# A change to a kernel

A Trainium2 kernel in raw Bass. Each change is traced through the code before it is run; then its result is given, and at the end why.

## The inputs

From the reference program:

~~~python
D_MODEL = 1024
BATCH = 1
SEQ = 512
DEPTH = 2
D_MIX = D_MODEL
RET_HEADS = 8
RET_DK = 64
RET_DV = 64
RET_CHUNK = 128
ROPE_BASE = 10000.0
NSA_HEADS = 8
NSA_KV_HEADS = 2
NSA_GROUP = NSA_HEADS // NSA_KV_HEADS
NSA_DH = 64
CMP_BLOCK = 32
CMP_STRIDE = 16
CMP_HIDDEN = 4 * NSA_DH
SLC_BLOCK = 64
SLC_TOPN = 16
WINDOW = 512
Q_BLOCK = 128
D_FF = 2816
CONV_WIDTH = 3
RMS_EPS = 1e-6
SEL_FORCE = 1e3
NEG_INF = -1e30
IN_SPLITS = (RET_HEADS * RET_DK, RET_HEADS * RET_DK, RET_HEADS * RET_DV, RET_HEADS * RET_DV, NSA_HEADS * NSA_DH, 6 * NSA_KV_HEADS * NSA_DH, 3 * NSA_HEADS)
IN_COLS = 2 * RET_HEADS * RET_DK + 2 * RET_HEADS * RET_DV + NSA_HEADS * NSA_DH + 6 * NSA_KV_HEADS * NSA_DH + 3 * NSA_HEADS
kernel_name = 'hybrid_retnet_nsa_convffn_sandwich'
_drawn_inputs = setup_inputs
def setup_inputs(seed: int = 0) -> dict:
    key = jax.random.key(seed)
    ks = jax.random.split(key, 24)
    nrm = lambda k, shape, s: jax.random.normal(k, shape, jnp.float32) * s
    gain = lambda k: 1.0 + 0.05 * jax.random.normal(k, (DEPTH, D_MODEL), jnp.float32)
    L = CMP_BLOCK * NSA_DH
    return {
        'x': nrm(ks[0], (BATCH, SEQ, D_MODEL), 1.0),
        'ln_mix_pre': gain(ks[1]),
        'ln_mix_post': gain(ks[2]),
        'ln_ffn_pre': gain(ks[3]),
        'ln_ffn_post': gain(ks[4]),
        'w_in': nrm(ks[5], (DEPTH, D_MODEL, IN_COLS), D_MODEL ** -0.5),
        'w_out': nrm(ks[6], (DEPTH, D_MIX, D_MODEL), D_MIX ** -0.5),
        'cmp_k_pos': nrm(ks[7], (DEPTH, CMP_BLOCK, NSA_DH), 0.1),
        'cmp_k_w1': nrm(ks[8], (DEPTH, L, CMP_HIDDEN), L ** -0.5),
        'cmp_k_b1': nrm(ks[9], (DEPTH, CMP_HIDDEN), 0.01),
        'cmp_k_w2': nrm(ks[10], (DEPTH, CMP_HIDDEN, NSA_DH), CMP_HIDDEN ** -0.5),
        'cmp_k_b2': nrm(ks[11], (DEPTH, NSA_DH), 0.01),
        'cmp_v_pos': nrm(ks[12], (DEPTH, CMP_BLOCK, NSA_DH), 0.1),
        'cmp_v_w1': nrm(ks[13], (DEPTH, L, CMP_HIDDEN), L ** -0.5),
        'cmp_v_b1': nrm(ks[14], (DEPTH, CMP_HIDDEN), 0.01),
        'cmp_v_w2': nrm(ks[15], (DEPTH, CMP_HIDDEN, NSA_DH), CMP_HIDDEN ** -0.5),
        'cmp_v_b2': nrm(ks[16], (DEPTH, NSA_DH), 0.01),
        'ffn_w_up': nrm(ks[17], (DEPTH, D_MODEL, 2 * D_FF), D_MODEL ** -0.5),
        'ffn_conv_w': nrm(ks[18], (DEPTH, CONV_WIDTH, 2 * D_FF), CONV_WIDTH ** -0.5),
        'ffn_conv_b': nrm(ks[19], (DEPTH, 2 * D_FF), 0.01),
        'ffn_w_down': nrm(ks[20], (DEPTH, D_FF, D_MODEL), D_FF ** -0.5),
    }
def setup_inputs(seed=0):
    import zlib
    import numpy as np
    out = dict(_drawn_inputs(seed))
    spreads = {}
    factors = {'cmp_k_pos': 6.716,
     'cmp_k_b1': 64.0,
     'cmp_k_b2': 64.0,
     'cmp_v_b1': 8.0,
     'cmp_v_b2': 4.471,
     'ffn_conv_b': 4.197}
    for name, (base, spread) in spreads.items():
        noise = np.random.default_rng([zlib.crc32(name.encode()), seed]).standard_normal(out[name].shape)
        drawn = base * np.exp(spread * noise) if base else spread * noise
        out[name] = jnp.asarray(drawn.astype(out[name].dtype))
    for name, factor in factors.items():
        out[name] = (out[name] * factor).astype(out[name].dtype)
    return out
~~~

## The kernel

This version passes the check below. Parts that the changes do not touch are left out, as marked.

~~~python
from contextlib import ExitStack
import numpy as np
import concourse.bass as bass
from concourse import mybir
F32 = mybir.dt.float32
F32R = mybir.dt.float32r
BF16 = mybir.dt.bfloat16
ACT = mybir.ActivationFunctionType
ALU = mybir.AluOpType
AXX = mybir.AxisListType.X
P = 128
DEPTH, SEQ, D = 2, 512, 1024
T = SEQ // P
KD = D // P
RH, DK = 8, 64
NH, NKV, DH = 8, 2, 64
G = NH // NKV
CB, CS = 32, 16
NC = (SEQ - CB) // CS + 1
NCP = 32
HID = 4 * DH
FF = 2816
KF = FF // P
EPS = 1e-6
NEG = -1e30
# ... lines 26 to 32 stand in the diff
RING = 6
QUAD = 4
C_T = 0
C_TV = C_T + 16
NTV = 2 * NKV * DH + 3 * NH
C_MIX = C_TV + 4
MIXED = [("f", 0), ("f", 1), ("k", 0), ("k", 1), ("k", 2), ("f", 2), ("k", 3), ("f", 3), ("v", 0), ("v", 1), ("f", 4),
         ("v", 2), ("v", 3), ("f", 5), ("f", 6), ("f", 7)]
C_AT = {what: C_MIX + n for n, what in enumerate(MIXED)}
C_WO = C_MIX + len(MIXED)
C_UP = C_WO + 8
# ... lines 44 to 55 left out
NCONST = O_II + P // 2
Q_POS = 0
Q_B1 = Q_POS + 2 * 16
Q_W2 = Q_B1 + 4
Q_B2K = Q_W2 + 4 * DH
Q_CV = Q_B2K + 2
NPAR = Q_CV + 2 * KF * 4
MIDDLE = [("turn", 0), ("first", 0), ("score", 0), ("second", 0), ("zb", 0), ("out", 0),
          ("turn", 1), ("first", 1), ("score", 1), ("norm", 0), ("second", 1), ("zb", 1), ("out", 1), ("k", 0),
          ("turn", 2), ("k", 1), ("first", 2), ("score", 2), ("norm", 1), ("k", 2), ("second", 2), ("out", 2),
          ("k", 3), ("keep", 2), ("turn", 3), ("first", 3), ("hidden", 0), ("score", 3), ("norm", 2), ("second", 3),
# ... lines 67 to 73 stand in the diff
        def sb(name, shape, dt=F32, stack=ctx):
            return stack.enter_context(nc.sbuf_tensor(name, shape, dt))
        sems = {}
        def sem(name, per_layer, start=0):
            s = ctx.enter_context(nc.semaphore(name))
            sems[name] = (s, per_layer, start)
            return s
        def upto(s, layer, count):
            per, start = next((n, f) for q, n, f in sems.values() if q is s)
            assert count + start > 0, s
            return layer * per + (count + start)
# ... lines 85 to 89 left out
        act_hi = sb("act_hi", [P, KD, SEQ], F32R)
        act_lo = sb("act_lo", [P, KD, SEQ], F32R)
# ... lines 92 to 95 left out
        with ExitStack() as keys:
            KH = sb("KH", [P, 2 * NKV, SEQ], F32R, keys)
            KL = sb("KL", [P, 2 * NKV, SEQ], F32R, keys)
# ... lines 99 to 120 left out
        VS = sb("VS", [P, T, 2 * NKV, 2 * DH], F32R)
        KcH = sb("KcH", [P, NKV * NCP], F32R)
        KcL = sb("KcL", [P, NKV * NCP], F32R)
        VcS = sb("VcS", [NCP, NKV, 2 * DH], F32R)
        kcf = sb("kcf", [DH, NKV * NCP])
        vcf = sb("vcf", [NCP, NKV, DH])
        with ExitStack() as mixer:
            qr = sb("qr", [P, T, RH * DK], F32, mixer)
            with ExitStack() as ret:
# ... lines 130 to 145 left out
                zf = sb("zf", [P, 16, NKV, NCP], F32, ret)
                zs = sb("zs", [P, 16, 2, NKV * NCP], F32R, ret)
                hraw = sb("hraw", [P, HID], F32, ret)
                hid = sb("hid", [P, 2, 2, NKV * NCP], F32, ret)
# ... lines 150 to 153 left out
            QS = sb("QS", [P, NH, SEQ], F32R, mixer)
            E = sb("E", [P, EB, G, SEQ], F32, mixer)
            cE = sb("cE", [P, NKV, T * G, NCP], F32, mixer)
        with ExitStack() as ffn:
            gff = sb("gff", [P, KF, SEQ], F32, ffn)
            cv = sb("cv", [P, 2, 2, SEQ], F32, ffn)
            g_hi = sb("g_hi", [P, 2, SEQ], F32R, ffn)
            g_lo = sb("g_lo", [P, 2, SEQ], F32R, ffn)
# ... lines 162 to 227 left out
        head_sum = sem("head_sum", 4)
        y_step = sem("y_step", 8)
        y_turned = sem("y_turned", 4)
        y_h = sem("y_h", 4)
        y_l = sem("y_l", 4)
        k_h = sem("k_h", 8)
        k_l = sem("k_l", 8)
        q_h = sem("q_h", 8)
        q_l = sem("q_l", 8)
        cs_done = sem("cs_done", 2)
# ... lines 238 to 253 stand in the diff
        s_done = sem("s_done", len(JOBS))
        m_step = sem("m_step", len(JOBS))
        e_done = sem("e_done", G * NU)
        rec_done = sem("rec_done", 2 * NU)
        p_scaled = sem("p_scaled", G * NU)
        NI = T * NKV + 2 * NKV * T * (T + 1) // 2
        pt_done = sem("pt_done", NI)
        pth = sem("pth", NI)
        ptl = sem("ptl", NI)
        pv_done = sem("pv_done", NI)
        oa_done = sem("oa_done", T * NKV)
        of_done = sem("of_done", 2 * T * NKV)
        oh_done = sem("oh_done", T * NKV)
        ol_done = sem("ol_done", T * NKV)
        wo_done = sem("wo_done", 6)
        cv0 = sem("cv0", 2 * KF)
        cv_step = sem("cv_step", 4 * KF, start=AHEAD)
        gelu_done = sem("gelu_done", KF)
        g_ready = sem("g_ready", KF)
        gh = sem("gh", KF)
# ... lines 274 to 294 stand in the diff
            at = len(ITEMS)
            ITEMS += [(n, n // 2, j) for j in range(i + 1)]
            if b == 1:
                ITEMS.append((None, n // 2, 0))
            UNIT_ITEMS.append(range(at, len(ITEMS)))
        assert len(ITEMS) == NI
        FIRST_OF_V = {v: min(k for k, it in enumerate(ITEMS) if it[1] == v) for v in range(T * NKV)}
        LAST_OF_V = {v: max(k for k, it in enumerate(ITEMS) if it[1] == v) for v in range(T * NKV)}
        last_turn = lambda n: max(k for k, it in enumerate(ITEMS) if it[0] == n)
        E_AT, E_AFTER, last_user, slot, room = [], [], {}, -1, 0
        for n, (i, g, b) in enumerate(UNITS):
            width = P * (i + 1)
            if room < width or 2 * width > SEQ:
                slot, room, after = (slot + 1) % EB, SEQ, last_user.get((slot + 1) % EB)
            E_AT.append((slot, SEQ - room))
# ... lines 310 to 322 stand in the diff
                              if JOBS[z][1] < 2 * p + 2 <= JOBS[z][1] + JOBS[z][2]]
        RS_RET = lambda n: 2 * n
        START, MID, TURN = 0, 1, 2
        tau_of = lambda kind, layer: 2 * layer + kind
        LAST = NTAU - 1
        pairs = lambda *whats: [(what, t) for t in range(T) for what in whats]
        START_ACT = [("sp", 0), ("w", 0), ("act", 0), ("sp", 1), ("w", 1), ("sp", 2), ("act", 1), ("w", 2), ("sp", 3),
                     ("act", 2), ("w", 3), ("act", 3)]
        START_POOL = [("pre", 0), ("pre", 1), ("pre", 2), ("pre", 3)]
        START_DVE = [("h", 0), ("w", 0), ("lo", 0), ("h", 1), ("w", 1), ("lo", 1), ("h", 2), ("w", 2), ("lo", 2),
# ... lines 333 to 357 left out
        SQ_AT, RS_AT, XS_AT, XC_AT = {}, {}, {}, {}
# ... lines 359 to 392 left out
        def _(sp):
# ... lines 394 to 413 left out
            for l in range(DEPTH):
# ... lines 415 to 420 left out
                for c in range(C_TV, C_WO + 6):
                    load(l, c)
                sp.wait_ge(s_done, upto(s_done, l, len(JOBS)))
                sp.dma_start(g_all[:].rearrange("p a d -> p (a d)"),
                             gains[l:l + 1, :].broadcast_to([P, 4 * D])).then_inc(gains_loaded, 16)
                for c in range(C_WO + 6, NCH):
# ... lines 427 to 439 left out
        def _(pool):
# ... lines 441 to 478 left out
            for l in range(DEPTH):
                for c in range(4, C_MIX):
                    split_lo(l, c)
                for c in range(C_MIX, C_WO):
                    split_lo(l, c)
                    if c in RET_NORM_AFTER:
                        n = RET_NORM_AFTER[c]
                        pool.wait_ge(head_sum, upto(head_sum, l, n + 1))
                        if n:
                            pool.wait_ge(y_step, upto(y_step, l, 2 * n))
                            pool.wait_ge(hr_step, upto(hr_step, l, RS_RET(n)))
                        inv_root_heads(l, n)
                def scale(n, p):
                    i, g, b = UNITS[n]
# ... lines 493 to 505 left out
                def out_rest(v):
                    i, g = query_tile(v)
                    dst = (slice(None), slice(4 + 2 * g, 6 + 2 * g), slice(i * P, (i + 1) * P))
                    pool.wait_ge(oh_done, upto(oh_done, l, v + 1))
                    nc.gpsimd.tensor_tensor(act_lo[dst], o_f[:], r32(act_hi[dst]), ALU.subtract).then_inc(ol_done, 1)
                pool.wait_ge(inv_ready, upto(inv_ready, l, 1))
                for n, p in PAIRS[:EARLY // 2]:
                    scale(n, p)
                split_lo(l, C_WO)
                for k in range(NI + 4):
                    if k in WO_CHUNK_AT:
                        split_lo(l, WO_CHUNK_AT[k])
# ... lines 518 to 521 left out
                for c in range(C_WO + 6, C_UP):
# ... lines 523 to 528 left out
        def _(act):
# ... lines 530 to 533 left out
            def square(tau, what, t, out, src):
                at = SQ_AT[tau, what, t]
                if at > 1:
                    act.wait_ge(sq_done, at - 1)
# ... lines 538 to 545 left out
            def branch_done(layer, tau, half, t):
                if tau % 2 and half == 0 and t:
                    act.wait_ge(wo_done, upto(wo_done, layer, HALF_0.index(t) + 1))
                elif tau % 2 and half == 0:
                    chunk_used(act, layer, C_WO + 3)
                elif tau % 2:
                    tile_done(act, layer, wo_done, 1, t, C_WO + 7)
# ... lines 553 to 583 left out
            for l in range(DEPTH):
# ... lines 585 to 630 left out
                def keys_first(f):
                    chunk_used(act, l, C_AT["f", f])
                    for g in range(NKV):
                        for half in range(2):
                            nc.scalar.activation(KH[half * DH:(half + 1) * DH, 2 * (f - 2) + g, :],
                                                 bank[g * DH:(g + 1) * DH, F_BANK[f], :], ACT.Copy).then_inc(k_h, 1)
                def queries_first(f):
                    chunk_used(act, l, C_AT["f", f])
                    for m in range(2):
                        nc.scalar.activation(QS[m * DH:(m + 1) * DH, 2 * (f - 4) + m, :],
                                             bank[m * DH:(m + 1) * DH, F_BANK[f], :], ACT.Copy, scale=-SM)\
                            .then_inc(q_h, 1)
                act.wait_ge(par_loaded, upto(par_loaded, l, 32))
                for what, n in MIDDLE:
# ... lines 645 to 652 left out
                    if what == "keep":
                        (keys_first if n < 4 else queries_first)(n)
# ... lines 655 to 658 left out
                def compressed_keys():
                    act.wait_ge(kc_done, upto(kc_done, l, 1))
                    nc.scalar.activation(kcf[:], bank[0:DH, 0, 0:NKV * NCP], ACT.Identity,
                                         bias=par[0:DH, Q_B2K:Q_B2K + 1]).then_inc(kc_f, 1)
                    act.wait_ge(kc_f, upto(kc_f, l, 1))
                    for half in range(2):
                        nc.scalar.activation(KcH[half * DH:(half + 1) * DH, :], kcf[:], ACT.Copy).then_inc(kc_h, 1)
                def compressed_values():
                    act.wait_ge(vc_f, upto(vc_f, l, 1))
                    nc.scalar.activation(VcS[:, :, 0:DH], vcf[:], ACT.Copy).then_inc(vc_h, 1)
                def exps(z):
                    n, first, count = JOBS[z]
                    slot, col = E_AT[n]
                    width = P * (UNITS[n][0] + 1)
                    act.wait_ge(m_step, upto(m_step, l, z + 1))
                    if E_AFTER[n] is not None:
                        act.wait_ge(pt_done, upto(pt_done, l, last_turn(E_AFTER[n]) + 1))
                    if n >= SB:
                        act.wait_ge(rec_done, upto(rec_done, l, PAIR_NO[n - SB, (first + count - 1) // 2] + 1))
                    for q in range(count):
                        r = first + q
                        nc.scalar.activation(E[:, slot, r, col:col + width], bank[:, S_BANK(z), q * width:(q + 1) * width],
                                             ACT.Exp, bias=s_bias[:, n % SB, r:r + 1], scale=-1.0,
                                             accum_out=s_sum[:, n % SB, r:r + 1]).then_inc(e_done, 1)
                def y_round(n):
                    act.wait_ge(y_turned, upto(y_turned, l, n + 1))
                    nc.scalar.activation(act_hi[:, 0:4, n * P:(n + 1) * P],
                                         bank[:, 0, :].rearrange("p (k c) -> p k c", k=4), ACT.Copy).then_inc(y_h, 1)
# ... lines 687 to 702 stand in the diff
                    if k == 0:
                        act.wait_ge(y_step, upto(y_step, l, 8))
                    if k >= 2:
                        act.wait_ge(pv_done, upto(pv_done, l, k - 1))
                    nc.scalar.activation(pt_h[0:rows, k % 2, :], bank[0:rows, PT_BANK(k), :], ACT.Copy)\
                        .then_inc(pth, 1)
                def out_first(v):
                    act.wait_ge(pv_done, upto(pv_done, l, LAST_OF_V[v] + 1))
                    if v:
                        act.wait_ge(of_done, upto(of_done, l, 2 * v))
                    nc.scalar.activation(o_a[:], bank[0:DH, O_BANK(v), :], ACT.Copy).then_inc(oa_done, 1)
                def out_round(v):
                    i, g = query_tile(v)
                    act.wait_ge(of_done, upto(of_done, l, 2 * v + 2))
                    nc.scalar.activation(act_hi[:, 4 + 2 * g:6 + 2 * g, i * P:(i + 1) * P], o_f[:], ACT.Copy)\
                        .then_inc(oh_done, 1)
                for k in range(NI + 4):
                    if k + 1 in WO_CHUNK_AT:
                        hi(l, WO_CHUNK_AT[k + 1])
                    if k < NI:
                        p_round(k)
                    for g in range(NKV):
                        if k == CMP_AT[g] + 1:
                            act.wait_ge(c_step, upto(c_step, l, 7 * g + 3))
# ... lines 727 to 734 stand in the diff
                        out_first(ITEMS[k - 3][1])
                    if k - 4 in LAST_OF_V.values():
                        out_round(ITEMS[k - 4][1])
                for c in range(C_WO + 6, C_UP):
                    hi(l, c)
                transition(l, tau_of(MID, l))
                def conv_first(it, p, s, first=False):
                    chunk_used(act, l, C_UP + it * QUAD + 2 * p + s)
                    if l or first is False:
                        act.wait_ge(g_ready, l * KF + it * 2)
# ... lines 745 to 769 left out
                for k in range(2, KF):
                    chunk_used(act, l, C_DN - 1 + max(k - 1 - KD + 2, 0) if k >= 2 + KD else C_DN - 1)
# ... lines 772 to 776 left out
        def _(dve):
# ... lines 778 to 833 left out
            for l in range(DEPTH):
                dve.wait_ge(tables_loaded, 16)
                def rotate(m, dst, t, b):
                    at = 16 * m + 4 * t
# ... lines 838 to 846 left out
                    dve.wait_ge(rot_step, upto(rot_step, l, at))
# ... lines 848 to 851 left out
                    dve.wait_ge(rot_step, upto(rot_step, l, at + 3))
# ... lines 853 to 892 left out
                def states(n):
# ... lines 894 to 901 left out
                    at = 3 * n - 2
                    dve.wait_ge(state_step, upto(state_step, l, at))
# ... lines 904 to 907 left out
                    dve.wait_ge(state_step, upto(state_step, l, at + 2))
# ... lines 909 to 915 left out
                def gate_out(n):
                    dve.wait_ge(osq_ready, upto(osq_ready, l, n + 1))
                    nc.vector.tensor_tensor(bank[:, 6, :], bank[:, 6, :], sg[:, n, :], ALU.mult).then_inc(y_step, 1)
                def outputs(n):
                    dve.wait_ge(hr_step, upto(hr_step, l, RS_RET(n) + 2))
                    dve.wait_ge(y_step, upto(y_step, l, 2 * n + 1))
                    nc.vector.tensor_tensor(qr[:, n, :].rearrange("p (h e) -> p h e", h=RH),
                                            bank[:, 6, :].rearrange("p (h e) -> p h e", h=RH),
                                            head_rstd[:].unsqueeze(2).broadcast_to([P, RH, DK]), ALU.mult)\
                        .then_inc(y_step, 1)
                def z_build(s):
# ... lines 927 to 931 left out
                    for half in range(2):
                        rows = slice(half * DH, (half + 1) * DH)
                        for g in range(NKV):
# ... lines 935 to 944 left out
                def keys_rest(f):
                    dve.wait_ge(k_h, upto(k_h, l, 4 * (f - 1)))
                    for g in range(NKV):
                        for half in range(2):
                            rows = slice(half * DH, (half + 1) * DH)
                            minus(KL[rows, 2 * (f - 2) + g, :], bank[g * DH:(g + 1) * DH, F_BANK[f], :],
                                  r32(KH[rows, 2 * (f - 2) + g, :])).then_inc(k_l, 1)
                def queries_rest(f):
                    dve.wait_ge(q_h, upto(q_h, l, 2 * (f - 3)))
                    for m in range(2):
                        nc.vector.scalar_tensor_tensor(
                            out=QS[(1 - m) * DH:(2 - m) * DH, 2 * (f - 4) + m, :],
                            in0=bank[m * DH:(m + 1) * DH, F_BANK[f], :], scalar=-SM,
                            in1=r32(QS[m * DH:(m + 1) * DH, 2 * (f - 4) + m, :]), op0=ALU.mult, op1=ALU.subtract)\
                            .then_inc(q_l, 1)
                dve.wait_ge(par_loaded, upto(par_loaded, l, 32))
                for what, n in MIDDLE:
# ... lines 962 to 975 left out
                    if what == "keep":
                        (keys_rest if n < 4 else queries_rest)(n)
# ... lines 978 to 985 left out
                def compressed_rests():
                    dve.wait_ge(vc_done, upto(vc_done, l, 1))
                    nc.vector.tensor_tensor(vcf[:], bank[0:NCP, 4, 0:NKV * DH]
                                            .rearrange("p (g d) -> p g d", g=NKV),
                                            b2v[:].unsqueeze(1).broadcast_to([NCP, NKV, DH]), ALU.add)\
# ... lines 991 to 994 left out
                def compressed_values_rest():
                    dve.wait_ge(vc_h, upto(vc_h, l, 1))
                    minus(VcS[:, :, DH:2 * DH], vcf[:], r32(VcS[:, :, 0:DH])).then_inc(vc_l, 1)
                def minima(z):
                    n, first, count = JOBS[z]
                    width = P * (UNITS[n][0] + 1)
# ... lines 1001 to 1003 left out
                    nc.vector.tensor_reduce(out=s_bias[:, n % SB, first:first + count],
                                            in_=bank[:, S_BANK(z), 0:count * width]
# ... lines 1006 to 1008 left out
                def y_rest(n):
                    dve.wait_ge(y_h, upto(y_h, l, n + 1))
                    minus(act_lo[:, 0:4, n * P:(n + 1) * P], bank[:, 0, :].rearrange("p (k c) -> p k c", k=4),
                          r32(act_hi[:, 0:4, n * P:(n + 1) * P])).then_inc(y_l, 1)
                def compressed_first(g):
                    at, b = 7 * g, CMP_BANK[g]
                    rows = bank[:, b, :].rearrange("p (r c) -> p r c", c=NCP)
                    stat = c_stat[:, g * 16:g * 16 + 16]
                    dve.wait_ge(cs_done, upto(cs_done, l, g + 1))
                    nc.vector.tensor_reduce(out=stat, in_=rows, axis=AXX, op=ALU.min).then_inc(c_step, 1)
                    dve.wait_ge(c_step, upto(c_step, l, at + 1))
                    nc.vector.tensor_scalar(stat, stat, -NEG_GUARD, None, ALU.min).then_inc(c_step, 1)
                    dve.wait_ge(c_step, upto(c_step, l, at + 2))
                    nc.vector.tensor_tensor(cE[:, g], rows, stat.unsqueeze(2).broadcast_to([P, 16, NCP]),
# ... lines 1023 to 1036 stand in the diff
                    minus(pt_l[0:rows, k % 2, :], bank[0:rows, PT_BANK(k), :], r32(pt_h[0:rows, k % 2, :]))\
                        .then_inc(ptl, 1)
                def out_sum(v):
                    i, g = query_tile(v)
                    dve.wait_ge(oa_done, upto(oa_done, l, v + 1))
                    if v:
                        dve.wait_ge(ol_done, upto(ol_done, l, v))
                    for m in range(2):
                        view = lambda ap: ap.rearrange("p (a b c) -> p a b c", a=2, b=2)[:, :, m, :]
                        nc.vector.tensor_tensor(o_f[m * DH:(m + 1) * DH, :, :],
                                                view(bank[DH:P, O_BANK(v), :]), view(o_a[:]), ALU.add)\
                            .then_inc(of_done, 1)
                def compressed_step(g, n):
                    at = 7 * g
                    rec = c_rec[:, g * 16:g * 16 + 16]
                    if n == 2:
                        dve.wait_ge(c_exp, upto(c_exp, l, g + 1))
                        nc.vector.reduce_sum(rec, cE[:, g], AXX).then_inc(c_step, 1)
                    if n == 3:
                        dve.wait_ge(c_step, upto(c_step, l, at + 4))
                        nc.vector.scalar_tensor_tensor(
                            out=rec.rearrange("p (t r) -> p t r", t=T), in0=rec.rearrange("p (t r) -> p t r", t=T),
                            scalar=1e-30,
                            in1=gate_inv[:].rearrange("p t (g r b) -> p g t r b", g=NKV, b=3)[:, g, :, :, 0],
                            op0=ALU.max, op1=ALU.mult).then_inc(c_step, 1)
                    if n == 4:
                        dve.wait_ge(c_step, upto(c_step, l, at + 5))
                        nc.vector.reciprocal(rec, rec).then_inc(c_step, 1)
                    if n == 5:
                        dve.wait_ge(c_step, upto(c_step, l, at + 6))
                        nc.vector.tensor_tensor(cE[:, g], cE[:, g], rec.unsqueeze(2).broadcast_to([P, T * G, NCP]),
                                                ALU.mult).then_inc(c_step, 1)
                for k in range(NI + 3):
                    if k < NI:
                        p_rest(k)
                    if k == CMP_AT[1]:
                        compressed_first(1)
                    for g in range(NKV):
# ... lines 1075 to 1082 stand in the diff
                        out_sum(ITEMS[k - 3][1])
                dve.wait_ge(gains_loaded, upto(gains_loaded, l, 16))
                transition(tau_of(MID, l), g_all[:, 0, :], g_all[:, 1, :])
                taps = par[:, Q_CV:Q_CV + 8 * KF].rearrange("p (n q) -> p n q", q=4)
                def ff_rest(k):
                    dve.wait_ge(gh, upto(gh, l, k + 1))
                    minus(ff_lo(k), gff[:, k, :], r32(ff_hi(k))).then_inc(gl, 1)
                def conv_step(it, first=False):
                    for p in range(2):
                        for s in range(2):
                            col = it * 2 + (s * KF + p)
# ... lines 1094 to 1096 left out
                            nc.vector.scalar_tensor_tensor(
                                out=y[:, 1:SEQ], in0=u[:, 0:SEQ - 1], scalar=taps[:, col:col + 1, 1],
                                in1=y[:, 1:SEQ], op0=ALU.mult, op1=ALU.add).then_inc(cv_step, 1)
                            dve.wait_ge(cv_step, l * (4 * KF) + it * 8 + (4 * p + 2 * s + 1 + AHEAD))
                            nc.vector.scalar_tensor_tensor(
                                out=y[:, 2:SEQ], in0=u[:, 0:SEQ - 2], scalar=taps[:, col:col + 1, 0],
                                in1=y[:, 2:SEQ], op0=ALU.mult, op1=ALU.add).then_inc(cv_step, 1)
# ... lines 1104 to 1117 left out
        def _(pe):
# ... lines 1119 to 1135 left out
            def token_block(layer, first, width, b0, done, before, order=BY_CHUNK, turns={}):
                for c, t in order:
# ... lines 1138 to 1141 left out
                    for kk in range(2):
# ... lines 1143 to 1147 left out
                        for n, (a, b) in enumerate(passes(rows, w)):
                            last = mm(bank[:, b0 + t, 0:width], a, b, start=(k == 0 and n == 0),
                                      stop=(k == KD - 1 and n == 2))
# ... lines 1151 to 1154 left out
            def feature_tile(layer, f, ks):
                c = C_AT["f", f]
                s = slot_of(layer, c)
                arrived(layer, c)
                for k in ks:
                    cols = slice(k * P, (k + 1) * P)
                    for n, (a, v) in enumerate(passes((w_hi[:, s, cols], w_lo[:, s, cols]),
                                                      (act_hi[:, k, :], act_lo[:, k, :]))):
                        last = mm(bank[:, F_BANK[f], :], a, v, start=(k == 0 and n == 0),
                                  stop=(k == KD - 1 and n == 2))
                if k == KD - 1:
                    last.then_inc(w_used, 1)
            pe.wait_ge(masks_loaded, 16)
            pe.wait_ge(const_cast, 3)
            for l in range(DEPTH):
# ... lines 1170 to 1217 left out
                def ret_out(n):
# ... lines 1219 to 1229 left out
                    if n:
                        pe.wait_ge(y_step, upto(y_step, l, 2 * n))
# ... lines 1232 to 1261 left out
                for what, n in MIDDLE:
# ... lines 1263 to 1274 left out
                    if what == "first":
# ... lines 1276 to 1281 left out
                        feature_tile(l, n, range(0, 4))
                    if what == "second":
                        feature_tile(l, n, range(4, KD))
                def second_layer():
                    pe.wait_ge(hid_ready, upto(hid_ready, l, 4))
                    w2 = par[:, Q_W2:Q_B2K].rearrange("p (s m d) -> p s m d", s=2, m=2)
                    for m in range(2):
                        last = mm(bank[0:DH, 0, 0:NKV * NCP], w2[:, 0, m, :], hid[:, 0, m, :],
                                  start=(m == 0), stop=(m == 1))
                    last.then_inc(kc_done, 1)
                    pe.wait_ge(q_l, upto(q_l, l, 2))
                    for g in range(NKV):
# ... lines 1294 to 1298 left out
                def job_scores(z):
                    n, first, count = JOBS[z]
                    i, g, b = UNITS[n]
# ... lines 1302 to 1308 left out
                    pe.wait_ge(q_l, upto(q_l, l, 2 * ((G * g + first + count - 1) // 2 + 1)))
                    diagonal = bank[:, S_BANK(z), 0:count * width].rearrange("p (q c) -> p q c", q=count)[:, :, P * i:width]
                    mm(diagonal, ident_b[:], causal_b[:].unsqueeze(1).broadcast_to([P, count, P]), start=True,
                       stop=False, skip_group_check=True)
                    for q in range(count):
                        query = QS[:, G * g + first + q, i * P:(i + 1) * P]
                        dst = bank[:, S_BANK(z), q * width:(q + 1) * width]
                        mm(dst, query, KH[:, 2 * b + g, 0:width], start=False, stop=False, skip_group_check=True)
                        last = mm(dst, query, KL[:, 2 * b + g, 0:width], start=False, stop=True,
                                  skip_group_check=True)
                    last.then_inc(s_done, 1)
                def compressed_scores(g, t):
                    b = CMP_BANK[g]
                    if t == 0:
# ... lines 1323 to 1330 stand in the diff
                    for r in range(G):
                        at = (t * G + r) * NCP
                        q = QS[:, G * g + r, t * P:(t + 1) * P]
                        for m, key in enumerate((KcH, KcL)):
                            last = mm(bank[:, b, at:at + NCP], q, key[:, g * NCP:(g + 1) * NCP],
                                      start=False, stop=(m == 1), skip_group_check=True)
                    if t == T - 1:
                        last.then_inc(cs_done, 1)
# ... lines 1339 to 1345 stand in the diff
                        last = nc.tensor.transpose(bank[:, 0, a * P:(a + 1) * P], qr[:, n, a * P:(a + 1) * P], ident)
                    last.then_inc(y_turned, 1)
                def wo_half_0(t, c):
# ... lines 1349 to 1361 stand in the diff
                        cols = slice(kk * 512, (kk + 1) * 512)
                        rows = (act_hi[:, k, t * P:(t + 1) * P], act_lo[:, k, t * P:(t + 1) * P])
                        for n, (a, b) in enumerate(passes(rows, (w_hi[:, s, cols], w_lo[:, s, cols]))):
                            last = mm(bank[:, t, :], a, b, start=(k == 0 and n == 0), stop=(k == KD - 1 and n == 2))
                    if t == (HALF_0_FIRST, HALF_0)[c // 2][-1]:
# ... lines 1367 to 1377 stand in the diff
                    if n == 2:
# ... lines 1379 to 1385 stand in the diff
                    if k >= 2:
                        pe.wait_ge(ptl, upto(ptl, l, k - 1))
                    else:
                        pe.wait_ge(q_l, upto(q_l, l, 4))
                        pe.wait_ge(vc_f, upto(vc_f, l, 1))
                    if n is None:
                        i, g = query_tile(v)
                        pe.wait_ge(c_step, upto(c_step, l, 7 * g + 7))
                        for r in range(G):
                            last = nc.tensor.transpose(bank[0:NCP, PT_BANK(k), r * P:(r + 1) * P],
# ... lines 1396 to 1400 left out
                            last = nc.tensor.transpose(bank[:, PT_BANK(k), r * P:(r + 1) * P],
                                                       E[:, E_AT[n][0], r, E_AT[n][1] + j * P:E_AT[n][1] + (j + 1) * P], ident)
                    last.then_inc(pt_done, 1)
                def product(k):
                    n, v, j = ITEMS[k]
                    first = k == FIRST_OF_V[v]
                    o = bank[:, O_BANK(v), :]
                    if first:
                        if v >= 2:
                            pe.wait_ge(of_done, upto(of_done, l, 2 * (v - 1)))
# ... lines 1411 to 1417 stand in the diff
                        w, rows = VcS[:, g, :], NCP
                    else:
                        i, g, b = UNITS[n]
                        w, rows = VS[:, j, 2 * b + g, :], P
                    pe.wait_ge(ptl, upto(ptl, l, k + 1))
                    mm(o, w, pt_h[0:rows, k % 2, :], start=first, stop=False)
                    mm(o, w, pt_l[0:rows, k % 2, :], start=False, stop=(k == LAST_OF_V[v])).then_inc(pv_done, 1)
                for k in range(NI):
                    turn_p(k)
                    if k >= 2:
# ... lines 1428 to 1437 stand in the diff
                        turn_y(Y_AT.index(k))
                    for t, c in WO_AT.get(k, ()):
                        wo_half_0(t, c)
                product(NI - 2)
                product(NI - 1)
                def last_of_half_0():
                    for t in (1, 0):
                        for c in (2, 3):
                            wo_half_0(t, c)
                def before(c, t):
# ... lines 1448 to 1450 left out
                token_block(l, C_WO + 4, 512, 4, wo_done, before, BY_TILE,
                            {(1, 0): last_of_half_0, (2, 2): turn_mid(0), (2, 3): turn_mid(1)})
                def up_tile(c, first, end, b, ks=range(KD)):
                    s = slot_of(l, C_UP + c)
                    for k in ks:
                        cols = slice(k * P, (k + 1) * P)
                        for n, (a, v) in enumerate(passes((w_hi[:, s, cols], w_lo[:, s, cols]),
                                                          (act_hi[:, k, first:end], act_lo[:, k, first:end]))):
                            last = mm(bank[:, b, first:end], a, v, start=(k == 0 and n == 0),
                                      stop=(k == KD - 1 and n == 2), skip_group_check=True)
                    return last
                early = SEQ // 2
                pe.wait_ge(act_l, upto(act_l, l, 12))
                for s, b in enumerate(FIRST_BANKS):
# ... lines 1465 to 1468 left out
                    up_tile(s, 0, early, b, range(4, KD))
# ... lines 1470 to 1472 left out
                for s, b in enumerate(FIRST_BANKS):
                    up_tile(s, early, SEQ, b).then_inc(w_used, 1)
                for it in range(1, KF // 2):
                    for s in range(QUAD):
                        arrived(l, C_UP + QUAD * it + s)
                        pe.wait_ge(cv_step, l * (4 * KF) + it * 8 + (2 * s + 2))
                        up_tile(QUAD * it + s, 0, SEQ, s).then_inc(w_used, 1)
# ... lines 1480 to 1520 left out
def _constants():
# ... lines 1522 to 1524 left out
    ang = (np.arange(SEQ, dtype=f)[:, None] * inv[None, :]).astype(f)
# ... lines 1526 to 1541 left out
    tok = np.arange(SEQ).reshape(T, P).T[:, :, None]
# ... lines 1543 to 1546 left out
def _stream(w_in, w_out, kw1, vw1, w_up, w_down):
# ... lines 1548 to 1552 left out
    def feature(c, w):
        st[:, c] = w.reshape(DEPTH, KD, P, P).transpose(0, 2, 1, 3).reshape(DEPTH, P, CW)
# ... lines 1555 to 1558 left out
    col = lambda s: w_in[:, :, kv + s * NKV * DH:kv + (s + 1) * NKV * DH]
    token(C_TV, np.concatenate([col(3), col(5), w_in[:, :, kv + 6 * NKV * DH:]], axis=-1))
# ... lines 1561 to 1567 left out
    for half in range(2):
        token(C_WO + 4 * half, w_out[:, :, half * 512:(half + 1) * 512])
# ... lines 1570 to 1586 left out
def kernel(x, ln_mix_pre, ln_mix_post, ln_ffn_pre, ln_ffn_post, w_in, w_out, cmp_k_pos, cmp_k_w1, cmp_k_b1,
# ... lines 1588 to 1597 left out
    arrays = {
        "x_in": a(x).reshape(SEQ, D),
# ... lines 1600 to 1609 left out
    x_out = nc.dram_tensor("x_out", (SEQ, D), F32, kind="ExternalOutput").ap()
    build(nc, **args, x_out=x_out)
    r = run_bass_kernel_spmd(nc, [arrays], core_ids=[0])
    return r.results[0]["x_out"].reshape(1, SEQ, D)
~~~

## The check

Each version is built for the chip and then run in the instruction-level simulator with its race detector on. The run must end, and the outputs must be finite and agree with the reference within bounds. A version can fail by a data race, a semaphore race, a deadlock, NaN or inf, wrong values, a read of memory that it has not written, or a refusal by the build. The simulator fills memory that was never written with NaN and refuses most reads of bytes that still belong to an earlier tile.

## Change 1, to the kernel above

~~~diff
--- before.py
+++ after.py
@@ -26,7 +26,7 @@
 NEG_GUARD = -1e29
 SM = DH ** -0.5
 EB = 4
-EARLY = 16
+EARLY = 12
 SB = 8
 NTAU = 2 * DEPTH + 1
 CW = 1024
@@ -67,7 +67,7 @@
           ("out", 3), ("keep", 3), ("v", 0), ("first", 4), ("norm", 3), ("v", 1), ("second", 4), ("keep", 4),
           ("v", 2), ("v", 3)]
 RET_NORM_AFTER = {C_MIX + 4: 0, C_MIX + 6: 1, C_MIX + 9: 2, C_MIX + 11: 3}
-F_BANK = (0, 1, 1, 7, 4, 5, 0, 0)
+F_BANK = (0, 1, 1, 7, 4, 5, 0, 6)
 def build(nc, x_in, wstream, gains, pars, b2v_in, consts, x_out):
     ctx = ExitStack()
     with ctx:
@@ -238,16 +238,17 @@
         c_step = sem("c_step", 14)
         c_exp = sem("c_exp", 2)
         NU = T * NKV * 2
-        JOBS = [(n, r, 1) for p in range(2) for n in range(4) for r in (2 * p, 2 * p + 1)]
+        JOBS = [(n, r, 1) for units, p in (((0, 1), 0), ((0, 1), 1), ((2, 3), 0), ((2, 3), 1))
+                for n in units for r in (2 * p, 2 * p + 1)]
         for n in range(4, NU):
-            per_bank = SEQ // (P * (T - n // 2 % T))
+            per_bank = SEQ // (P * (T - n // (2 * NKV)))
             JOBS += [(n, r, per_bank) for r in range(0, G, per_bank)]
         EXP_NO = {}
         for n, r, count in JOBS:
             for q in range(count):
                 EXP_NO[n, r + q] = len(EXP_NO) + 1
         heads_through = [EXP_NO[n, r + count - 1] for n, r, count in JOBS]
-        PAIRS = [(0, 0), (1, 0), (2, 0), (3, 0), (0, 1), (1, 1), (2, 1), (3, 1)]
+        PAIRS = [(0, 0), (1, 0), (0, 1), (1, 1), (2, 0), (3, 0), (2, 1), (3, 1)]
         PAIRS += [(n, p) for n in range(4, NU) for p in range(2)]
         PAIR_NO = {pair: at for at, pair in enumerate(PAIRS)}
         scaled_through = lambda n, r: 2 * PAIR_NO[n, r // 2] + r % 2 + 1
@@ -274,21 +275,20 @@
         gl = sem("gl", KF)
         dn_done = sem("dn_done", 2 * T - 2)
         stored = sem("stored", 0)
-        S_BANK = lambda z: 1 + z % 3 if z < 38 else 1 + z % 2 if z < 42 else 1
+        S_BANK = lambda z: 1 + z % 3 if z < 32 else 1 + z % 2 if z < 40 else 1
         LAST_IN_BANK = lambda z: max(y for y in range(z) if S_BANK(y) == S_BANK(z))
         PT_BANK = lambda k: 4 + k % 2
         O_BANK = lambda v: 6 + v % 2
         HALF_0_FIRST, HALF_0 = (0, 3, 2, 1), (3, 2, 1, 0)
-        CMP_BANK, CMP_AT = (7, 0), (0, 22)
-        Q7_AT = 1
-        Y_AT = (10, 12, 14, 16)
-        WO_AT = {24: [(0, 0)], 26: [(0, 1)], 28: [(3, 0)], 31: [(3, 1)], 36: [(2, 0)], 37: [(2, 1)], 38: [(3, 2)],
-                 39: [(3, 3)], 41: [(1, 0)], 43: [(1, 1)], 44: [(2, 2)], 47: [(2, 3)]}
+        CMP_BANK, CMP_AT = (7, 0), (0, 6)
+        Y_AT = (8, 10, 12, 14)
+        WO_AT = {16: [(0, 0)], 19: [(0, 1)], 22: [(3, 0)], 24: [(3, 1)], 26: [(3, 2)], 28: [(3, 3)], 32: [(2, 0)],
+                 34: [(2, 1)], 37: [(2, 2)], 39: [(2, 3)], 41: [(1, 0)], 43: [(1, 1)]}
         ff_hi = lambda k: g_hi[:, k, :] if k < 2 else act_hi[:, (k - 2) % KD, :]
         ff_lo = lambda k: g_lo[:, k, :] if k < 2 else act_lo[:, (k - 2) % KD, :]
-        WO_CHUNK_AT = {1: C_WO + 1, 8: C_WO + 2, 17: C_WO + 3, 27: C_WO + 4, 33: C_WO + 5}
-        UNITS = [(i, g, b) for g in range(NKV) for i in reversed(range(T)) for b in range(2)]
-        query_tile = lambda v: (T - 1 - v % T, v // T)
+        WO_CHUNK_AT = {4: C_WO + 1, 11: C_WO + 2, 17: C_WO + 3, 30: C_WO + 4, 38: C_WO + 5}
+        UNITS = [(i, g, b) for i in reversed(range(T)) for g in range(NKV) for b in range(2)]
+        query_tile = lambda v: (T - 1 - v // NKV, v % NKV)
         ITEMS = []
         UNIT_ITEMS = []
         for n, (i, g, b) in enumerate(UNITS):
@@ -310,13 +310,13 @@
             E_AFTER.append(after)
             room -= width
             last_user[slot] = n
-        UNIT_SCORES = {4: (3, 4), 5: (5, 6), 6: (7,), 7: (9,), 8: (11, 12, 13, 14), 9: (15, 16, 17, 18),
-                       10: (19, 20, 21, 22), 11: (23, 24, 25, 26), 12: (28, 30), 13: (32, 34), 14: (36,), 15: (38,)}
+        UNIT_SCORES = {2: (1, 2), 3: (3, 4), 4: (5, 6, 7, 8), 5: (9, 10, 11, 12), 6: (13, 14, 15, 16), 7: (17, 18, 19, 20),
+                       8: (21, 23), 9: (25, 26), 10: (27, 28), 11: (29, 30), 12: (32,), 13: (34,), 14: (36,), 15: (38,)}
         SCORES_AT = {}
         for n, places in UNIT_SCORES.items():
             for at in places:
                 SCORES_AT[EARLY + len(SCORES_AT)] = at
-                assert at >= last_turn(E_AFTER[n]) and at + 4 <= UNIT_ITEMS[n][0], n
+                assert (E_AFTER[n] is None or at >= last_turn(E_AFTER[n])) and at + 4 <= UNIT_ITEMS[n][0], n
         assert len(SCORES_AT) + EARLY == len(JOBS)
         jobs_at = lambda k: [z for z, at in SCORES_AT.items() if at == k]
         pairs_at = lambda k: [(JOBS[z][0], p) for z in jobs_at(k) for p in range(2)
@@ -687,16 +687,16 @@
                 for z in range(EARLY):
                     if z == 1:
                         hidden(1)
+                    if z in (3, 8):
+                        queries_first(5 if z == 3 else 6)
+                    exps(z)
+                    if z == 2:
+                        compressed_keys()
+                    if z == 4:
+                        compressed_values()
                     if z == 6:
-                        queries_first(5)
-                    exps(z)
-                    if z == 4:
-                        compressed_keys()
-                    if z == 8:
-                        compressed_values()
-                    if z == 10:
                         hi(l, C_WO)
-                queries_first(6)
+                queries_first(7)
                 def p_round(k):
                     rows = NCP if ITEMS[k][0] is None else P
                     act.wait_ge(pt_done, upto(pt_done, l, k + 1))
@@ -727,8 +727,6 @@
                             nc.scalar.activation(cE[:, g], cE[:, g], ACT.Exp, scale=-1.0).then_inc(c_exp, 1)
                     for z in jobs_at(k - 1):
                         exps(z)
-                    if k == Q7_AT + 8:
-                        queries_first(7)
                     if k in Y_AT:
                         y_round(Y_AT.index(k))
                     if k - 3 in LAST_OF_V.values():
@@ -1023,14 +1021,17 @@
                                             ALU.subtract).then_inc(c_step, 1)
                 for z in range(EARLY):
                     minima(z)
-                    if z == 4:
+                    if z == 2:
                         compressed_rests()
-                    if z == 6:
+                    if z == 3:
                         queries_rest(5)
+                    if z == 5:
+                        compressed_values_rest()
                     if z == 8:
-                        compressed_values_rest()
-                compressed_first(0)
-                queries_rest(6)
+                        queries_rest(6)
+                    if z == 10:
+                        compressed_first(0)
+                queries_rest(7)
                 def p_rest(k):
                     rows = NCP if ITEMS[k][0] is None else P
                     dve.wait_ge(pth, upto(pth, l, k + 1))
@@ -1075,8 +1076,6 @@
                         compressed_step(g, k - CMP_AT[g])
                     for z in jobs_at(k):
                         minima(z)
-                    if k == Q7_AT + 8:
-                        queries_rest(7)
                     if k - 1 in Y_AT:
                         y_rest(Y_AT.index(k - 1))
                     if k - 3 in LAST_OF_V.values():
@@ -1323,8 +1322,6 @@
                         pe.wait_ge(kc_l, upto(kc_l, l, 2))
                         pe.wait_ge(k_l, upto(k_l, l, 8))
                         pe.wait_ge(q_l, upto(q_l, l, 4 * (g + 1)))
-                        if g:
-                            pe.wait_ge(y_l, upto(y_l, l, 4))
                         mask = cmask_b[:].rearrange("p (t c) -> p t c", t=T)
                         mm(bank[:, b, :], ident_b[:], mask.unsqueeze(2).broadcast_to([P, T, G, NCP]),
                            start=True, stop=False, skip_group_check=True)
@@ -1339,7 +1336,7 @@
                 def turn_y(n):
                     if n == 0:
                         pe.wait_ge(y_step, upto(y_step, l, 8))
-                        pe.wait_ge(q_l, upto(q_l, l, 8))
+                        pe.wait_ge(c_step, upto(c_step, l, 7 + 3))
                     else:
                         pe.wait_ge(y_l, upto(y_l, l, n))
                     for a in range(4):
@@ -1349,13 +1346,11 @@
                     arrived(l, C_WO + c)
                     if c == 0:
                         pe.wait_ge(y_l, upto(y_l, l, 4))
-                        if t == 0:
-                            pe.wait_ge(c_step, upto(c_step, l, 7 + 3))
-                        else:
+                        if t:
                             z = max(z for z in range(len(JOBS)) if S_BANK(z) == t)
                             pe.wait_ge(e_done, upto(e_done, l, heads_through[z]))
                     if c == 2:
-                        pe.wait_ge(ol_done, upto(ol_done, l, T + T - t))
+                        pe.wait_ge(ol_done, upto(ol_done, l, NKV * (T - t)))
                     for kk in range(2):
                         k = 2 * c + kk
                         s = slot_of(l, C_WO + c)
@@ -1367,11 +1362,13 @@
                         last.then_inc(w_used, 1)
                     elif c == 3:
                         last.then_inc(wo_done, 1)
-                EARLY_AFTER = {1: (0,), 2: (1,), 3: (2,), 4: (3,), 5: (4,), 6: (5,), 7: (6,), 8: (7,), 10: (8,), 11: (9, 10),
-                               12: (11,), 13: (12,), 14: (13,), 15: (14, 15)}
-                for n in range(2 * KD):
+                EARLY_AFTER = {1: (0,), 3: (1,), 5: (2,), 7: (3,), 10: (4,), 11: (5,), 13: (6,), 15: (7,), 18: (8,), 20: (9,),
+                               22: (10,), 23: (11,)}
+                for n in range(3 * KD):
                     if n == KD:
                         pe.wait_ge(kc_f, upto(kc_f, l, 1))
+                    if n == 2 * KD:
+                        pe.wait_ge(y_step, upto(y_step, l, 8))
                     feature_tile(l, 5 + n // KD, range(n % KD, n % KD + 1))
                     for z in EARLY_AFTER.get(n, ()):
                         job_scores(z)
@@ -1379,7 +1376,7 @@
                         turn_hidden(1)
                     if n == 5:
                         second_layer()
-                    if n >= 12:
+                    if 12 <= n < 16:
                         compressed_scores(0, n - 12)
                 def turn_p(k):
                     n, v, j = ITEMS[k]
@@ -1411,7 +1408,7 @@
                         elif v:
                             pe.wait_ge(c_step, upto(c_step, l, 3))
                         else:
-                            pe.wait_ge(y_step, upto(y_step, l, 8))
+                            pe.wait_ge(q_l, upto(q_l, l, 8))
                     if n is None:
                         pe.wait_ge(vc_l, upto(vc_l, l, 1))
                         g = query_tile(v)[1]
@@ -1428,10 +1425,6 @@
                         product(k - 2)
                     for z in jobs_at(k):
                         job_scores(z)
-                    if Q7_AT <= k < Q7_AT + KD:
-                        if k == Q7_AT:
-                            pe.wait_ge(q_l, upto(q_l, l, 6))
-                        feature_tile(l, 7, range(k - Q7_AT, k - Q7_AT + 1))
                     if CMP_AT[1] - T <= k < CMP_AT[1]:
                         compressed_scores(1, k - CMP_AT[1] + T)
                     if k in Y_AT:
~~~

### Trace

1. Hunks in diff order.
 - `EARLY` goes from 16 to 12.
 - `F_BANK[7]` goes from bank 0 to bank 6.
 - `JOBS` and `PAIRS` are reordered, and `per_bank` now divides by `2 * NKV`.
 - `S_BANK` thresholds become 32 and 40; `CMP_AT`, `Y_AT`, `WO_AT` and `WO_CHUNK_AT` move; `Q7_AT` goes.
 - `UNITS` and `query_tile` become tile-major instead of group-major.
 - `UNIT_SCORES` is rewritten, and its assert admits a `None` predecessor.
 - ACT early loop: `queries_first(5)`, `queries_first(6)`, `compressed_keys`, `compressed_values` and `hi` move; `queries_first(7)` now closes the loop.
 - ACT main loop loses `queries_first(7)`.
 - DVE early loop: `queries_rest`, `compressed_rests`, `compressed_values_rest` and `compressed_first(0)` move.
 - DVE main loop loses `queries_rest(7)`.
 - PE: the `y_l` wait in `compressed_scores` goes; `turn_y(0)` waits on `c_step` 10 instead of `q_l` 8; the `wo_half_0` waits change.
 - PE early loop: `EARLY_AFTER` is rewritten, the loop runs to `3 * KD`, and a `y_step` 8 wait is added at n = 16.
 - PE: `product`'s first wait becomes `q_l` 8, and feature 7 leaves the main loop.

2. Tables by hand. `UNITS` is (3,0,0), (3,0,1), (3,1,0), (3,1,1), (2,0,0) and so on.
 `JOBS`: z 0-3 are units 0,1 with r 0,1; z 4-7 are units 0,1 with r 2,3; z 8-11 are units 2,3 with r 0,1; z 12-15 are units 2,3 with r 2,3.
 Units 4-7 give 16 jobs (per_bank 1), units 8-11 give 8 (per_bank 2), units 12-15 give 4 (per_bank 4). The total is 44.
 `UNIT_SCORES` has 2+2+16+8+4 = 32 places, and 32 + 12 = 44, so the count assert holds.
 NI is 8 + 40 = 48. The last items of v are 8, 17, 24, 31, 36, 41, 44, 47. `query_tile(v)` = (3 - v//2, v%2) agrees with `v = n // 2`.

3. Does feature 7 in bank 6 overwrite the retention output? `gate_out` and `outputs` read `bank[:, 6, :]`, ending at `y_step` 8. PE waits for exactly `y_step` 8 at n = 16. The next user of bank 6 is `product(0)` on `O_BANK(0)` = 6, which now waits for `q_l` 8, the end of `queries_rest(7)`; that call itself waited on `q_h` 8, so the ACT read is over too. This closes.

4. Bank 0: feature 6 starts at n = 8 behind `kc_f`. `compressed_scores(1, 0)` runs at k = 2 and waits `q_l` 4 * 2 = 8, so feature 6 has been read. `turn_y(0)` at k = 8 waits `c_step` 10, the third step of `compressed_first(1)`, its last read of bank 0. `wo_half_0(0, 0)` at k = 16 waits `y_l` 4. The dropped `y_l` wait belonged to the old order, in which the turns came first. This closes.

5. Score banks against `w_out`: the last jobs in banks 3, 2 and 1 are z = 29, 39 and 43, scored at k = 18, 30 and 38. The first writes there are at k = 22, 32 and 41, behind `e_done` through those jobs. For `ol_done`, t = 3 needs v 0 and 1, so 2 = NKV * (4 - 3); t = 2 needs 4. Both fit.

6. Early loop, first trips, layer 0. `q_l` counts two per feature tile: f4 gives 2 (from "keep" in `MIDDLE`), f5 4, f6 6, f7 8.
 PE `job_scores(z)` waits `upto(q_l, l, 2 * ((G * g + first + count - 1) // 2 + 1))`.
 For z = 0: g = 0, first = 0, so 2. That is met.
 ACT at z = 1 runs `hidden(1)`, PE turns it at n = 2, and `second_layer` comes at n = 5 after job 2. ACT then does `exps(2)` and `compressed_keys`; PE's `kc_f` wait at n = 8 can be met.

7. Middle trip, z = 4, issued at n = 10: unit 0, r = 2, wait 2 * (2 // 2 + 1) = 4. On DVE, `queries_rest(5)` follows `minima(3)`, before `minima(4)`. It needs `q_h` 4 from `queries_first(5)`, which ACT issues before `exps(3)`, after feature 5 ends at n = 7. So `q_l` reaches 4 before DVE needs job 4. No cycle at z = 4.

8. z = 8, issued at n = 18 (`18: (8,)`). `JOBS[8]` is (2, 0, 1), and `UNITS[2]` is (3, 1, 0), so g = 1. The wait is 2 * ((4 + 0 + 1 - 1) // 2 + 1) = 2 * 3 = 6. It is a true need: the query is `QS[:, 4, ...]`, which f6 writes (2 * (6 - 4) = 4).
 Who brings `q_l` to 6? Only `queries_rest(6)` on DVE. The new loop reads `minima(z)` first and only afterwards `if z == 8:` `queries_rest(6)`. So `minima(8)` stands in front of it on the same queue.

9. Can `minima(8)` finish before job 8? It reduces `bank[:, S_BANK(8), ...]`, bank 3, which job 8's matmuls fill. Its wait lines (1001 to 1003) are left out; a read of job 8's scores has to wait for `s_done` 9, and job 8's `last.then_inc(s_done, 1)` is the ninth increment. The Trainium skill's PSUM page says an engine reading a bank that TensorE writes has to be semaphore-guarded, and that VectorE's queue is strict FIFO, so `queries_rest(6)` cannot overtake.
 Therefore PE at n = 18 holds for `q_l` 6 with the value at 4; DVE at `minima(8)` holds for `s_done` 9 with the value at 8.

10. Can another engine break the cycle? ACT issues `queries_first(6)` before `exps(8)`, after feature 6 ends at n = 15, so `q_h` reaches 6, but ACT never increments `q_l`. ACT then stops in `exps(8)` on `m_step` 9. In the version before the change units 0-3 were all g = 0, needing `q_l` 4 at most in the early loop, so the new unit order creates this need.

11. Remaining places: `compressed_first(0)` after `minima(10)` needs `cs_done` 1, from n = 15, which PE passes. The y turns at k = 8 to 14 and the compressed items at k = 8 and 17 have their `c_step` 7 and 14 by k = 5 and 11 on DVE. No further fault shows.

12. Weighing: the cycle between `job_scores(8)` and `minima(8)` lies on every schedule and is met in layer 0, before any output is stored. Bank 6 and bank 0 reuse closed on their waits. The forecast is a hang, with PE, DVE and ACT all stopped.

Verdict before the run: it deadlocks (chance of passing: 3 in 100).

### Result

The version deadlocked.

~~~text
DeadlockException: Deadlock detected!
simulate(): machine quiescent with 57 timeline(s) still parked — deadlock:
  core 0 I-138: parked on SemWait { wait: SyncWait { sync_type: semaphore, id: 108, ant_name: Some("w_used"), wait_mode: sem_ge_imm, wait_value: Some(36), wait_reg: None }, receive_overhead_ns: 0 }
  core 0 I-1852: parked on SemWait { wait: SyncWait { sync_type: semaphore, id: 174, ant_name: Some("m_step"), wait_mode: sem_ge_imm, wait_value: Some(9), wait_reg: None }, receive_overhead_ns: 8 }
  core 0 I-3990: parked on SemWait { wait: SyncWait { sync_type: semaphore, id: 173, ant_name: Some("s_done"), wait_mode: sem_ge_imm, wait_value: Some(9), wait_reg: None }, receive_overhead_ns: 7 }
[cut]
~~~

## Trying a fix

Steps 8 to 10 found it: `s_done` 9 on I-3990 is `minima(8)`, `m_step` 9 on I-1852 is `exps(8)`. The printed part of the cut message omits the `q_l` 6 wait. `queries_rest(6)` must precede `minima(8)`; ACT's order already fits.

~~~diff
--- before.py
+++ after.py
@@ -1028,5 +1028,5 @@
                     if z == 5:
                         compressed_values_rest()
-                    if z == 8:
+                    if z == 7:
                         queries_rest(6)
                     if z == 10:
~~~

After `minima(7)`, `queries_rest(6)` needs `q_h` 6, which ACT gives after `exps(7)` and the end of feature 6 at n = 15. Neither needs job 8, so `q_l` reaches 6 and PE passes n = 18. Jobs 12 to 15 need 8, supplied before the main loop. No count changes. The remaining risk is a fault behind the hang: buffer or bank reuse under the new order, partly governed by left-out lines. Chance of passing: 83 in 100.

The patched version passed the check.

The pass confirms that the placement of `queries_rest(6)` caused the hang; the patched version was not run on a chip. It cures the fault without a new wait and adds no order that job 8 did not already impose, since `minima(8)` needs job 8 and job 8 needs `queries_rest(6)`. Testing for z = 8 ahead of `minima(z)`, as ACT does, gives the same order. After `minima(6)` would be too early: `queries_first(6)` follows `exps(7)`, which needs `minima(7)`.

## Why change 1 failed

The rule comes from the code: an increment that a wait needs must not stand, on its engine's in-order queue, behind an instruction that depends on that wait. Before the change units 0 to 3 all had g = 0, so their jobs asked `q_l` for at most 4 and `queries_rest(6)` could follow the whole early loop. A chip would hang too: the semaphores and the in-order VectorE queue that the Trainium skill's PSUM page states are the same there; not run.

The trace in hindsight. The forecast was right. Steps 8 to 10 decided it and hold. Step 9 rested on the left-out wait lines of `minima`, and the message's park on `s_done` confirms that wait; the park on `m_step` confirms step 10. Step 11 is loose about the y turns: `turn_y(0)` waits for `c_step` 10, as step 4 says, and the later turns for `y_l`; only the compressed items wait for 7 and 14. Its conclusion does not change. The patched version, which differs from the failing one only in this placement, bears out the conclusions of steps 3 to 5 and 11 under this check, for bank 6, bank 0 and the score banks; it settles nothing about a chip.

To carry over. When a change reorders work units, recompute the semaphore count that each job waits for, and check that the instruction supplying that count is queued before anything on its engine that needs the job's result.
